# A change to a kernel

A Trainium2 kernel in raw Bass. Each change is traced through the code before it is run; then its result is given, and at the end why.

## The inputs

From the reference program:

~~~python
D_MODEL = 1024
BATCH = 1
SEQ = 512
DEPTH = 1
HEAD_DIM = 64
MIX_WIDTH = D_MODEL
DIFF_VDIM = 2 * HEAD_DIM
DIFF_HEADS = (MIX_WIDTH // 2) // DIFF_VDIM
SB_HEADS = (MIX_WIDTH // 2) // HEAD_DIM
DIFF_QK = DIFF_HEADS * 2 * HEAD_DIM
DIFF_V = DIFF_HEADS * DIFF_VDIM
SB_W = SB_HEADS * HEAD_DIM
IN_COLS = 2 * DIFF_QK + DIFF_V + 3 * SB_W
Q_BLOCK = 128
N_GROUPS = 4
EXPERTS_PER_GROUP = 8
TOP_K_IN_GROUP = 2
D_EXPERT = 256
N_MOD = 6
EPS = 1e-6
kernel_name = "hymba_diff_stickbreak_hmoe_block"
_drawn_inputs = setup_inputs
def setup_inputs(seed: int = 0) -> dict:
    key = jax.random.key(seed)
    ks = jax.random.split(key, 24)
    f32 = jnp.float32
    L, D, d = DEPTH, D_MODEL, HEAD_DIM
    G, E, F = N_GROUPS, EXPERTS_PER_GROUP, D_EXPERT
    nrm = lambda k, shape, s: jax.random.normal(k, shape, f32) * s
    return {
        "x": nrm(ks[0], (BATCH, SEQ, D), 1.0),
        "c": nrm(ks[1], (BATCH, D), 1.0),
        "w_ada": nrm(ks[2], (L, D, N_MOD * D), 0.5 * D ** -0.5),
        "b_ada": nrm(ks[3], (L, N_MOD * D), 0.02),
        "g_attn": 1.0 + nrm(ks[4], (L, D), 0.05),
        "w_in": nrm(ks[5], (L, D, IN_COLS), D ** -0.5),
        "q_norm_g": 1.0 + nrm(ks[6], (L, d), 0.05),
        "k_norm_g": 1.0 + nrm(ks[7], (L, d), 0.05),
        "lambda_q1": nrm(ks[8], (L, d), 0.1),
        "lambda_k1": nrm(ks[9], (L, d), 0.1),
        "lambda_q2": nrm(ks[10], (L, d), 0.1),
        "lambda_k2": nrm(ks[11], (L, d), 0.1),
        "diff_out_g": 1.0 + nrm(ks[12], (L, DIFF_VDIM), 0.05),
        "sb_out_g": 1.0 + nrm(ks[13], (L, d), 0.05),
        "w_out": nrm(ks[14], (L, MIX_WIDTH, D), MIX_WIDTH ** -0.5),
        "g_ffn": 1.0 + nrm(ks[15], (L, D), 0.05),
        "w_group": nrm(ks[16], (L, D, G), D ** -0.5),
        "b_group": nrm(ks[17], (L, G), 0.01),
        "w_erouter": nrm(ks[18], (L, G, D, E), D ** -0.5),
        "b_expert": nrm(ks[19], (L, G, E), 0.01),
        "w1": nrm(ks[20], (L, G, E, D, F), D ** -0.5),
        "w3": nrm(ks[21], (L, G, E, D, F), D ** -0.5),
        "w2": nrm(ks[22], (L, G, E, F, D), F ** -0.5),
    }
def setup_inputs(seed=0):
    import zlib
    import numpy as np
    out = dict(_drawn_inputs(seed))
    spreads = {}
    factors = {'g_attn': 3.439,
     'q_norm_g': 6.832,
     'k_norm_g': 7.317,
     'lambda_q1': 4.368,
     'lambda_k1': 8.0,
     'lambda_q2': 8.0,
     'diff_out_g': 5.338,
     'sb_out_g': 4.548,
     'g_ffn': 3.164,
     'b_group': 8.0,
     'b_expert': 8.0}
    for name, (base, spread) in spreads.items():
        noise = np.random.default_rng([zlib.crc32(name.encode()), seed]).standard_normal(out[name].shape)
        drawn = base * np.exp(spread * noise) if base else spread * noise
        out[name] = __import__('jax').numpy.asarray(drawn.astype(out[name].dtype))
    for name, factor in factors.items():
        out[name] = (out[name] * factor).astype(out[name].dtype)
    return out
~~~

## The kernel

This version passes the check below. Parts that the changes do not touch are left out, as marked.

~~~python
from contextlib import ExitStack
# ... lines 2 to 7 stand in the diff
ACT = mybir.ActivationFunctionType
X = mybir.AxisListType.X
P = 128
T = 512
D = 1024
NT = T // P
KD = D // P
HD = 64
DH = 4
# ... lines 17 to 19 left out
E = G * EG
# ... lines 21 to 24 left out
MAXOV = 2 * T // (C + 1)
NQ = E // 2
NQOV = (MAXOV + 1) // 2
# ... lines 28 to 34 left out
XT_BANK = (2, 3, 4, 5, 6, 7, 1, 2)
def plan_jobs():
    head = [("qk", n) for n in range(8)] + [("v", t, 0) for t in range(NT)] + [("gate", 0, 0), ("gate", 0, 1)]
    steps = {s: [] for s in range(20)}
    halves = [(job, part) for job in [("sq", n) for n in range(4)] + [("sk", n) for n in range(4)]
              + [("v", n, 1) for n in range(NT)] for part in range(2)]
    for s in range(16):
        for _ in range(2 if s < 8 else 1):
# ... lines 43 to 45 left out
    steps[9] += [(("gate", 1, 0), None), (("shift_router",), None)]
    steps[11].append((("gate", 1, 1), None))
    ended = {s: [job for job, part in steps[s] if part != 0] for s in range(20)}
    order = head + [job for s in range(20) for job in ended[s]]
    return head, steps, ended, {j: n for n, j in enumerate(order)}
# ... lines 51 to 55 left out
def plan_transposes():
# ... lines 57 to 61 left out
    return order, {w: n for n, w in enumerate(order)}
def plan_releases(job_no):
    freed, count = {}, [0, 0]
    for job, n in sorted(job_no.items(), key=lambda kv: kv[1]):
        if job[0] == "qk":
            freed[job] = ("qk", job[1] + 1)
# ... lines 68 to 71 left out
def hymba_block(nc, x, c, w_ada, b_ada, g_attn, w_in, q_norm_g, k_norm_g, lambda_q1, lambda_k1,
                lambda_q2, lambda_k2, diff_out_g, sb_out_g, w_out, g_ffn, w_group, b_group,
                w_erouter, b_expert, w1, w3, w2, out):
    head_jobs, step_parts, step_jobs, job_no = plan_jobs()
    job_at = {n: job for job, n in job_no.items()}
    T_order, T_no = plan_transposes()
    freed = plan_releases(job_no)
    xn_dram = nc.dram_tensor("xn_rows", (T, D), F32, kind="Internal").ap()
    y_dram = nc.dram_tensor("pair_rows", (2 * T, D), F32, kind="Internal").ap()
# ... lines 81 to 98 stand in the diff
        small = sb("small", [P, 296])
        router_row = sb("router_row", [1, 2, NR])
        tri_bf = sb("tri_bf", [P, P], BF16)
        ones_bf = sb("ones_bf", [P, P], BF16)
# ... lines 103 to 115 stand in the diff
        x2T = work[:, 2048:4096].rearrange("p (r k) -> p r k", r=2)
        onehot = work[:, 2048:3072].rearrange("p (c s) -> p c s", c=2 * NT)
        rows = work[:, 4096:6144].rearrange("p (r k) -> p r k", r=2)
        heT = work[:, 0:2048].rearrange("p (r k) -> p r k", r=2)
        ysb = work[:, 2048:4096].rearrange("p (r k) -> p r k", r=2)
        gact, ge_act = work[:, 6144:6144 + F], work[:, 6144 + F:6144 + 2 * F]
        rt = work[:, 6656:8192]
        geT = rt[:, 0:FC * P]
        hT_f = hT[:].rearrange("p a b -> p (a b)")
        qk_f = qkT[:].rearrange("p a b -> p (a b)")
        val_f = val[:].rearrange("p a b -> p (a b)")
        mix_f = mixT[:].rearrange("p a b -> p (a b)")
        slots = [
            (hT_f[:, 0:2048], hT_f[:, 2048:4096], stage[:, 2, 0:2048]),
            (qk_f[:, 0:2048], qk_f[:, 2048:4096], qk_f[:, 4096:6144]),
            (qk_f[:, 6144:8192], val_f[:, 0:2048], val_f[:, 2048:4096]),
            (stage[:, 0, 0:2048], stage[:, 0, 2048:4096], stage[:, 1, 0:2048]),
            (mix_f[:, 0:2048], mix_f[:, 2048:4096], stage[:, 1, 2048:4096]),
            (alibi[:].rearrange("p a b -> p (a b)"), obuf[:].rearrange("p a b -> p (a b)"), stage[:, 2, 2048:4096]),
        ]
# ... lines 136 to 143 stand in the diff
        def fin_pair(t):
            n = t * 2048
            return stage[:].rearrange("p a b -> p (a b)")[:, n:n + 2048].rearrange("p (k n) -> p k n", k=2)
        at = [0]
        def cols(n):
            at[0] += n
            return small[:, at[0] - n:at[0]]
# ... lines 151 to 153 left out
        mod = cols(32).rearrange("p (v k) -> p v k", v=4)
# ... lines 155 to 158 left out
        mx, nmx, lsum, rl = (cols(4).rearrange("p (r m) -> p r m", r=2) for _ in range(4))
# ... lines 160 to 167 left out
        banks = ctx.enter_context(nc.psum_tensor("banks", [P, 8, 512], F32))
        zps = [banks[:, 3 * r:3 * r + 3, :].rearrange("p b k -> p (b k)") for r in range(2)]
        x_in, c_in, params_in, gate_bias_in = sem("x_in"), sem("c_in"), sem("params_in"), sem("gate_bias_in")
        first_in = [sem(f"first_in{n}") for n in range(8)]
        mod_params_in = sem("mod_params_in")
        piece_in = [sem("piece_in0"), sem("piece_in1")]
        quarter_in = [sem("quarter_in0"), sem("quarter_in1")]
        scale_used = sem("scale_used")
        consts_ready, memset_ready = sem("consts_ready"), sem("memset_ready")
# ... lines 177 to 183 stand in the diff
        qk_act, qk_dve, v_ready = sem("qk_act"), sem("qk_dve"), sem("v_ready")
        alibi_ready, lam_ready = sem("alibi_ready"), sem("lam_ready")
        score_done, max_ready, exp_ready, prob_ready = (sem(n) for n in (
            "score_done", "max_ready", "exp_ready", "prob_ready"))
        T_done, probT_ready, pv_done = sem("T_done"), sem("probT_ready"), sem("pv_done")
        o_copied, o_sums, o_rstd, o_ready, oT_done, mix_ready = (sem(n) for n in (
            "o_copied", "o_sums", "o_rstd", "o_ready", "oT_done", "mix_ready"))
        z_done, ln_ready, soft_raw, soft_ready, tri_done, stick_raw, stick_ready, spv_done = (sem(n) for n in (
            "z_done", "ln_ready", "soft_raw", "soft_ready", "tri_done", "stick_raw", "stick_ready", "spv_done"))
        y_done, y_scaled, x2_ready = sem("y_done"), sem("y_scaled"), sem("x2_ready")
        xnb_ready, xn_stored, fT_done, x2T_ready, logits_done = (sem(n) for n in (
            "xnb_ready", "xn_stored", "fT_done", "x2T_ready", "logits_done"))
        wrA_ready, row_ready, gate_ready = sem("wrA_ready"), sem("row_ready"), sem("gate_ready")
        g_exp_in, g_exp, d_in, d_exp = sem("g_exp_in"), sem("g_exp"), sem("d_in"), sem("d_exp")
        masks_ready, rank_done, onehot_ready, table_done, table_ready = (sem(n) for n in (
            "masks_ready", "rank_done", "onehot_ready", "table_done", "table_ready"))
        plan_ready = sem("plan_ready")
        w1_in, w3_in, w2_in = ([sem(f"w{k}_in{n}") for n in range(R)] for k in (1, 3, 2))
        rows_in = [sem("rows_in0"), sem("rows_in1")]
        rows_zero = sem("rows_zero")
        eT_done, he_mul, heT_ready, h_done, silu_ready, ge_ready, geT_done, geT_ready, ye_done, ysb_ready = (
            sem(n) for n in ("eT_done", "he_mul", "heT_ready", "h_done", "silu_ready", "ge_ready", "geT_done",
                             "geT_ready", "ye_done", "ysb_ready"))
        y_stored = [sem("y_stored0"), sem("y_stored1")]
        pairs_in = [sem(f"pairs_in{n}") for n in range(NT)]
        fin_a, fin_b, fin_c, out_stored = sem("fin_a"), sem("fin_b"), sem("fin_c"), sem("out_stored")
        eps_ready, consts_dve, lam_exp = sem("eps_ready"), sem("consts_dve"), sem("lam_exp")
        act_chain, dve_chain, pool_chain = sem("act_chain"), sem("dve_chain"), sem("pool_chain")
# ... lines 212 to 221 left out
        def piece(n):
            w = stage[:, n % 2, :].rearrange("p (k n) -> p k n", k=KD if n < 6 else 4)
            return w, piece_in[n % 2], 16 * (n // 2 + 1)
        def quarter(v, i):
            n = 4 * (v - 2) + i
            w = stage[:, 2, (n % 2) * 2048:(n % 2 + 1) * 2048].rearrange("p (k n) -> p k n", k=2)
# ... lines 228 to 230 left out
        scale_w = [stage[:, 2, :].rearrange("p (k n) -> p k n", k=4),
                   stage[:, 1, :].rearrange("p (k n) -> p k n", k=4)]
# ... lines 233 to 242 left out
        for g in range(G):
            params.append((wr[:, :, G + g * EG:G + (g + 1) * EG], w_erouter[:, g].rearrange("l (p k) e -> (l p) k e", k=KD)))
        for n, v in enumerate((lambda_q1, lambda_k1, lambda_q2, lambda_k2)):
            params.append((lam_in[:, n, :], row(v)))
        for m in range(2):
            part = slice(m * HD, (m + 1) * HD)
            params.append((gqk[part, 0:1], q_norm_g.rearrange("l (p o) -> (l p) o", o=1)))
# ... lines 250 to 255 stand in the diff
        def _(sp):
            def ada_quarter(dst, v, i):
                sp.dma_start(dst[i // 2][:, 2 * (i % 2):2 * (i % 2) + 2, :],
                             ada_v[:, 2 * i:2 * i + 2, v * D:(v + 1) * D]).then_inc(first_in[4 * v + i], 16)
            sp.wait_ge(c_in, 16)
            for i in range(4):
                ada_quarter(shift_w, SHIFT_A, i)
# ... lines 263 to 265 left out
            for n in range(8):
                if n == 1:
                    sp.wait_ge(scale_used, KD)
                if n >= 2:
                    sp.wait_ge(job_done, job_no[IN_LAST[n - 2]] + 1)
                dst, arrived, _ = piece(n)
                src = in_v[:, :, n * 512:(n + 1) * 512] if n < 6 else out_v[:, 4 * (n - 6):4 * (n - 6) + 4, :]
                sp.dma_start(dst, src).then_inc(arrived, 16)
# ... lines 274 to 286 left out
            sp.wait_ge(job_done, job_no[("v", 3, 1)] + 1)
# ... lines 288 to 324 left out
        def _(pool):
            chain = [0]
            def link(ins):
                chain[0] += 1
                ins.then_inc(pool_chain, 1)
                pool.wait_ge(pool_chain, chain[0])
# ... lines 331 to 341 left out
            link(g.iota(ramp, pattern=[[-1, T]], base=3 * P, channel_multiplier=1))
            for h in range(DH):
                slope = 2.0 ** (-8.0 * (h + 1) / DH)
                link(g.tensor_scalar(alibi[:, h, :], ramp, -slope, None, ALU.mult))
                g.affine_select(out=alibi[:, h, :], in_=alibi[:, h, :], pattern=[[-1, T]], compare_op=ALU.is_ge,
                                fill=-1e30, base=3 * P, channel_multiplier=1).then_inc(alibi_ready, 1)
            link(g.iota(ramp[:, 0:P], pattern=[[1, P]], base=0, channel_multiplier=0))
            g.tensor_copy(slot_iota, ramp[:, 0:P]).then_inc(memset_ready, 1)
# ... lines 350 to 354 left out
            g.tensor_copy(rev, ints[:, 72:80]).then_inc(memset_ready, 1)
            link(g.iota(ints[:, 48:56], pattern=[[T, 2], [P, NT]], base=1, channel_multiplier=1))
            g.tensor_copy(pair_id, ints[:, 48:56]).then_inc(memset_ready, 1)
            for n, v in enumerate((GATE_A, GATE_F)):
                g.dma_start(gates[:, n, :], row(b_ada[:, v * D:(v + 1) * D])).then_inc(gate_bias_in, 16)
            for v in range(GATE_A, GATE_F + 1):
                for i in range(4):
# ... lines 362 to 367 stand in the diff
            def mask_tiles(v, r, ready):
                v0 = v[:, r, :]
                a = v0[:, 0:1024].rearrange("p (b k) -> p b k", b=2)[:, :, 0:P]
                g.affine_select(out=a, in_=a, pattern=[[0, 2], [1, P]], compare_op=ALU.is_gt, fill=0.0,
                                base=0, channel_multiplier=-1)
                a = v0[:, 896:1152].rearrange("p (b k) -> p b k", b=2)
# ... lines 374 to 382 left out
            for w in range(2 * NT - 1):
                pool.wait_ge(y_scaled, w + 1)
                xh = xr[:, w // 2, (w % 2) * 512:(w % 2) * 512 + 512]
                g.tensor_tensor(xh, xh, obuf[:, w % 2, :], ALU.add).then_inc(x2_ready, 1)
# ... lines 387 to 390 left out
            def gather(q, r):
                g.indirect_dma_start(rows[:, r, :], None, xn_dram,
                                     bass.IndirectOffsetOnAxis(ap=tables[:, 0, q:q + 1], axis=0),
                                     bounds_check=T - 1, oob_is_err=False).then_inc(rows_in[r], 16)
            def scatter(q, r):
                g.indirect_dma_start(y_dram, bass.IndirectOffsetOnAxis(ap=tables[:, 1, q:q + 1], axis=0),
                                     ysb[:, r, :], None,
                                     bounds_check=2 * T - 1, oob_is_err=False).then_inc(y_stored[r], 16)
# ... lines 399 to 417 left out
        def _(act):
            chain = [0]
            def link(ins):
                chain[0] += 1
                ins.then_inc(act_chain, 1)
                act.wait_ge(act_chain, chain[0])
# ... lines 424 to 429 left out
            for dst, src in params:
                act.dma_start(dst, src).then_inc(params_in, 16)
# ... lines 432 to 434 left out
            for t in range(NT):
                link(a.activation(hT_f[:, 0:D], xr[:, t, :], ACT.Square, accum_out=ssx[:, t:t + 1]))
            link(a.activation(rx, ssx, ACT.Ln, bias=eps, scale=1.0 / D))
            link(a.activation(rx, rx, ACT.Exp, scale=-0.5))
            for t in range(NT):
                a.activation(xn[:, t, :].rearrange("p (k j) -> p k j", k=KD),
# ... lines 441 to 457 stand in the diff
                    act.wait_ge(qk_dve, n - 1)
                link(a.activation(rqk[:, n % 2, :], banks[:, 2 + n % 2, :], ACT.Ln, bias=eps, scale=1.0 / HD))
                a.activation(rqk[:, n % 2, :], rqk[:, n % 2, :], ACT.Exp, scale=-0.5).then_inc(rqk_ready, 1)
            def job_evac(job):
                n = job_no[job]
                src = banks[:, n % 2, :]
                if job[0] == "v":
                    act.wait_ge(job_done, n + 1)
                    a.activation(val[:, job[1], job[2] * 512:job[2] * 512 + 512], src, ACT.Copy).then_inc(bank_free[n % 2], 1)
                elif job[0] == "sq":
                    act.wait_ge(job_done, n + 1)
                    a.activation(qkT[:, 8 + job[1], :], src, ACT.Copy, scale=HD ** -0.5).then_inc(bank_free[n % 2], 1)
                elif job[0] == "sk":
# ... lines 471 to 479 stand in the diff
            def exp_unit(u):
                h, i = u // NT, u % NT
                act.wait_ge(max_ready, u + 1)
                for m in range(2):
                    v = prob[:, u % 2, m, 0:(i + 1) * P]
                    ins = a.activation(v, v, ACT.Exp, bias=nmx[:, u % 2, m:m + 1], accum_out=lsum[:, u % 2, m:m + 1])
                ins.then_inc(exp_ready, 1)
            def probT_evac(u):
# ... lines 488 to 491 left out
                a.activation(probT[:, u % 2, 0:(i + 1) * P], banks[:, 6, 0:(i + 1) * P], ACT.Copy).then_inc(probT_ready, 1)
            def out_rstd(f):
                n = 4 if f < DH else 8
                act.wait_ge(o_sums, f + 1)
                link(a.activation(ro[:, f % 2, 0:n], sso[:, f % 2, 0:n], ACT.Ln, bias=eps, scale=n / 512.0))
                a.activation(ro[:, f % 2, 0:n], ro[:, f % 2, 0:n], ACT.Exp, scale=-0.5).then_inc(o_rstd, 1)
            def mix_evac(f):
                act.wait_ge(T_done, T_no[("fin", f)] + 1)
                if f == DH:
                    act.wait_ge(job_done, job_no[("gate", 1, 1)] + 1)
                a.activation(mixT[:, f, :], banks[:, 6, :], ACT.Copy,
                             scale=out_g[:, f // DH:f // DH + 1]).then_inc(mix_ready, 1)
            def softplus_parts(n):
# ... lines 505 to 509 left out
                link(a.activation(v, v, ACT.Exp, scale=-1.0))
                a.activation(v, v, ACT.Ln, bias=1.0).then_inc(ln_ready, 1)
# ... lines 512 to 539 left out
            for t in range(NT):
                act.wait_ge(x2_ready, 2 * t + 2)
                link(a.activation(obuf[:, 2:4, :].rearrange("p a b -> p (a b)"), xr[:, t, :], ACT.Square,
                                  accum_out=ss2[:, t:t + 1]))
                link(a.activation(r2[:, t:t + 1], ss2[:, t:t + 1], ACT.Ln, bias=eps, scale=1.0 / D))
                link(a.activation(r2[:, t:t + 1], r2[:, t:t + 1], ACT.Exp, scale=-0.5))
                if t >= 2:
                    act.wait_ge(xn_stored, 16 * t)
                a.activation(xnb[:, t % 2, :].rearrange("p (k j) -> p k j", k=KD),
                             xr[:, t, :].rearrange("p (j k) -> p k j", k=KD), ACT.Copy,
                             scale=r2[:, t:t + 1]).then_inc(xnb_ready, 1)
# ... lines 551 to 557 left out
            def gate_pair(n):
# ... lines 559 to 561 left out
                a.activation(geT, banks[:, 3, 0:FC * P], ACT.Copy).then_inc(geT_ready, 1)
# ... lines 563 to 569 left out
            for t in range(NT):
                act.wait_ge(pairs_in[t], 16)
                a.activation(fin_pair(t)[:, 1, :], fin_pair(t)[:, 1, :], ACT.Copy,
                             scale=wpair[:, 1, t:t + 1]).then_inc(fin_a, 1)
        @block.vector
        def _(dve):
            chain = [0]
            def link(ins):
                chain[0] += 1
                ins.then_inc(dve_chain, 1)
                dve.wait_ge(dve_chain, chain[0])
            v = nc.vector
            def accumulate(dst, src, k, first):
                s = cs[:, k:k + 1]
                if first:
                    return v.tensor_scalar(dst, src, s, None, ALU.mult)
                return v.scalar_tensor_tensor(out=dst, in0=src, scalar=s, in1=dst, op0=ALU.mult, op1=ALU.add)
# ... lines 587 to 597 left out
            v.memset(halves[0:HD, 0:HD], 1.0).then_inc(consts_dve, 1)
            v.memset(halves[HD:P, HD:P], 1.0).then_inc(consts_dve, 1)
# ... lines 600 to 602 left out
            def ada_quarter(vec, i):
                if i == 0 and vec in (2, 3):
                    dve.wait_ge(col_a, 1)
                if i == 0 and vec == 4:
                    dve.wait_ge(job_done, job_no[("gate", 0, 1)] + 1)
                if i == 0 and vec == 5:
                    dve.wait_ge(job_done, job_no[("col", 2)] + 1)
                n, src, arrived, value = quarter(vec, i)
                dve.wait_ge(arrived, value)
                link(accumulate(acc[:, vec % 2, :], src[:, 0, :], 2 * i, i == 0))
                accumulate(acc[:, vec % 2, :], src[:, 1, :], 2 * i + 1, False).then_inc(ada_used, 1)
                dve.wait_ge(ada_used, n + 1)
            dve.wait_ge(mod_params_in, 32)
            dve.wait_ge(col_a, 1)
            v.tensor_tensor(mod[:, 0, :], banks[:, 0, 0:8], b_col[:, 0, :], ALU.add)
            link(v.tensor_tensor(mod[:, 1, :], banks[:, 0, 8:16], b_col[:, 1, :], ALU.add))
# ... lines 619 to 631 stand in the diff
            link(v.tensor_scalar(gqk[:, 0:1], gqk[:, 0:1], HD ** -0.5, None, ALU.mult))
            link(v.tensor_scalar(out_g[:, 0:1], out_g[:, 0:1], 1.0 - LAMBDA_INIT, None, ALU.mult))
            dve.wait_ge(lam_exp, 1)
# ... lines 635 to 650 stand in the diff
                src = banks[:, n % 2, :]
                if job[0] == "gate":
                    dve.wait_ge(gate_bias_in, 32)
                    dve.wait_ge(job_done, n + 1)
                    dst = gates[:, job[1], job[2] * 512:job[2] * 512 + 512]
                    v.tensor_tensor(dst, src, dst, ALU.add).then_inc(bank_free[n % 2], 1)
                elif job[0] == "col":
                    dve.wait_ge(job_done, n + 1)
                    w = job[1]
                    v.tensor_tensor(mod[:, w, :], src[:, 0:8], b_col[:, w, :], ALU.add).then_inc(bank_free[n % 2], 1)
                    dve.wait_ge(bank_free[n % 2], freed[job][1])
                    if w == 3:
                        link(v.scalar_tensor_tensor(out=mod[:, 3, :], in0=mod[:, 3, :], scalar=1.0,
                                                    in1=g_col[:, 1, :], op0=ALU.add, op1=ALU.mult))
                        v.tensor_tensor(wrA[:], wr[:], mod[:, 3, :].unsqueeze(2).to_broadcast([P, KD, NR]),
                                        ALU.mult).then_inc(wrA_ready, 1)
                elif job[0] == "shift_router":
                    dve.wait_ge(job_done, n + 1)
                    v.tensor_tensor(router_row[0:1, 1, :], src[0:1, 0:NR], router_row[0:1, 0, :],
                                    ALU.add).then_inc(bank_free[n % 2], 1)
            for job in head_jobs:
                job_evac(job)
            def max_unit(u):
# ... lines 674 to 680 left out
                for m in range(2):
                    ins = v.tensor_tensor_reduce(out=prob[:, u % 2, m, 0:W], in0=banks[:, 2 + 2 * (u % 2) + m, 0:W],
                                                 in1=alibi[:, h, T - W:T], scale=1.0, scalar=-3e38,
                                                 op0=ALU.add, op1=ALU.max, accum_out=mx[:, u % 2, m:m + 1])
                link(ins)
                v.tensor_scalar(nmx[:, u % 2, :], mx[:, u % 2, :], -1.0, None, ALU.mult).then_inc(max_ready, 1)
            def combine_unit(u):
# ... lines 688 to 691 left out
                link(v.tensor_scalar(rl[:, u % 2, 1:2], rl[:, u % 2, 1:2], neglam, None, ALU.mult))
                p0, p1 = prob[:, u % 2, 0, 0:W], prob[:, u % 2, 1, 0:W]
                link(v.tensor_scalar(p1, p1, rl[:, u % 2, 1:2], None, ALU.mult))
                v.scalar_tensor_tensor(out=p0, in0=p0, scalar=rl[:, u % 2, 0:1], in1=p1,
                                       op0=ALU.mult, op1=ALU.add).then_inc(prob_ready, 1)
            def out_sums(f):
# ... lines 698 to 702 left out
                o = obuf[:, f % 2, :]
# ... lines 704 to 707 left out
                sq = obuf[:, 2 + f % 2, :]
                link(v.tensor_tensor(sq, o, o, ALU.mult))
                v.tensor_reduce(sso[:, f % 2, 0:n], sq.rearrange("p (g w) -> p g w", g=n), X,
                                ALU.add).then_inc(o_sums, 1)
            def out_scale(f):
# ... lines 713 to 715 left out
                v.tensor_tensor(obuf[:, 2 + f % 2, :].rearrange("p (g w) -> p g w", g=n),
                                obuf[:, f % 2, :].rearrange("p (g w) -> p g w", g=n),
                                ro[:, f % 2, 0:n].unsqueeze(2).to_broadcast([P, n, w]), ALU.mult).then_inc(o_ready, 1)
            def softplus(n):
                dve.wait_ge(ln_ready, n + 1)
                v.scalar_tensor_tensor(out=soft[:, n % 2, :], in0=zps[n % 2][:, 0:ZCOLS], scalar=0.0,
                                       in1=soft[:, n % 2, :], op0=ALU.max, op1=ALU.add).then_inc(soft_raw, 1)
# ... lines 723 to 748 left out
            for w in range(2 * NT):
# ... lines 750 to 754 left out
                v.tensor_tensor(obuf[:, w % 2, :], banks[:, w % 5, :], gates[:, 0, (w % 2) * 512:(w % 2) * 512 + 512],
                                ALU.mult).then_inc(y_scaled, 1)
# ... lines 757 to 761 left out
            v.tensor_tensor(xh, xh, obuf[:, (2 * NT - 1) % 2, :], ALU.add).then_inc(x2_ready, 1)
# ... lines 763 to 804 left out
            v.tensor_tensor(ge, lg[:, :, 0:G], b3(kmax, G), ALU.subtract).then_inc(g_exp_in, 1)
# ... lines 806 to 812 left out
            v.tensor_tensor(dlt, kmax, m1, ALU.subtract).then_inc(d_in, 1)
# ... lines 814 to 818 left out
            v.tensor_tensor(masks[:, 2, :, :], masks[:, 0, :, :], masks[:, 1, :, :], ALU.add).then_inc(masks_ready, 1)
# ... lines 820 to 851 left out
            v.tensor_tensor(hot_col, hot_col, pair_id.unsqueeze(2).to_broadcast([P, 2 * NT, NCOL]),
                            ALU.mult).then_inc(onehot_ready, 1)
# ... lines 854 to 861 left out
            v.tensor_tensor(tables[:, 0, :], found, free, ALU.add).then_inc(table_ready, 1)
            dve.wait_ge(table_ready, 1)
            over = rt[0:1, 0:2 * NQOV * E].rearrange("p (b e) -> p b e", e=E)
            nover = sel[0:1, 0, 0:2 * NQOV]
            link(v.tensor_tensor(over, incl[0:1, :].unsqueeze(1).to_broadcast([1, 2 * NQOV, E]),
                                 b_iota[0:1, :].unsqueeze(2).to_broadcast([1, 2 * NQOV, E]), ALU.is_le))
            link(v.tensor_reduce(nover, over, X, ALU.add))
            link(v.tensor_scalar(plan[0:1, 0:2 * NQOV], nover, float(E - 1), None, ALU.min))
            last = plan[0:1, 2 * NQOV:2 * NQOV + 1]
            link(v.tensor_scalar(last, incl[0:1, E - 1:E], 1.0, None, ALU.add))
            v.tensor_scalar(last, last, 1, None, ALU.logical_shift_right).then_inc(plan_ready, 1)
            dve.wait_ge(g_exp, 1)
            link(v.tensor_reduce(gsum, ge, X, ALU.add))
            link(v.reciprocal(ggate, gsum))
            dve.wait_ge(d_exp, 1)
            link(v.tensor_scalar(den, dlt, 1.0, None, ALU.add))
            link(v.reciprocal(den, den))
            link(v.tensor_tensor(wpair[:, 0, :], den, ggate, ALU.mult))
            link(v.tensor_tensor(wpair[:, 1, :], wpair[:, 0, :], dlt, ALU.mult))
            def modulate(n, r):
                dve.wait_ge(eT_done, n)
                dst = heT[:, r, :].rearrange("p (k t) -> p k t", k=KD)
                src = banks[:, 0:2, :].rearrange("p b (k t) -> p (b k) t", t=P)
                v.tensor_tensor(dst, src, mod[:, 3, :].unsqueeze(2).to_broadcast([P, KD, P]), ALU.mult).then_inc(he_mul, 1)
                dve.wait_ge(he_mul, n)
                v.tensor_tensor(dst, dst, mod[:, 2, :].unsqueeze(2).to_broadcast([P, KD, P]), ALU.add).then_inc(heT_ready, 1)
            def gated(n):
                dve.wait_ge(silu_ready, n)
                v.tensor_tensor(ge_act, gact, banks[:, 2, F:2 * F], ALU.mult).then_inc(ge_ready, 1)
            def y_evac(n, r):
                dve.wait_ge(ye_done, n)
                v.tensor_tensor(ysb[:, r, :], banks[:, 4 + 2 * r:6 + 2 * r, :].rearrange("p b k -> p (b k)"),
                                gates[:, 1, :], ALU.mult).then_inc(ysb_ready, 1)
# ... lines 895 to 917 left out
            for t in range(NT):
                dve.wait_ge(pairs_in[t], 16)
                v.scalar_tensor_tensor(out=xr[:, t, :], in0=fin_pair(t)[:, 0, :], scalar=wpair[:, 0, t:t + 1],
                                       in1=xr[:, t, :], op0=ALU.mult, op1=ALU.add).then_inc(fin_b, 1)
                dve.wait_ge(fin_b, t + 1)
                dve.wait_ge(fin_a, t + 1)
                v.tensor_tensor(xr[:, t, :], xr[:, t, :], fin_pair(t)[:, 1, :], ALU.add).then_inc(fin_c, 1)
        @block.tensor
        def _(pe):
            mm = nc.tensor.matmul
            pe.wait_ge(consts_ready, 4)
            pe.wait_ge(consts_dve, 5)
            def x_T(k):
                for t in range(NT):
                    ins = nc.tensor.transpose(banks[:, XT_BANK[k], t * P:(t + 1) * P], xn[:, t, k * P:(k + 1) * P], ident)
                ins.then_inc(xT_done, 1)
            def column_sums(v, used):
                pe.wait_ge(used, KD)
                for k in range(KD):
                    ins = mm(banks[:, 0, 8 * v + k:8 * v + k + 1],
                             acc[:, v, :].rearrange("p (j k) -> p k j", k=KD)[:, k, :], ones[:, 0:1],
                             start=(v + k == 0), stop=True, skip_group_check=True)
                return ins
            column_sums(0, shift_used)
            pe.wait_ge(xn_ready, NT)
# ... lines 943 to 952 stand in the diff
            def run(job, part=None):
                ks = range(KD) if part is None else range(part * KD // 2, (part + 1) * KD // 2)
                n = job_no[job]
                bank = banks[:, n % 2, :]
                if n >= 2 and part != 1:
                    wait_freed(job_at[n - 2])
                kind = job[0]
                if kind in ("qk", "sq", "sk"):
                    n_in, ch = {"qk": (job[1] // 4, job[1] % 4), "sq": (3, job[1]), "sk": (4, job[1])}[kind]
                    w, arrived, value = piece(n_in)
                    pe.wait_ge(arrived, value)
                    for k in ks:
                        ins = mm(bank, w[:, k, ch * P:(ch + 1) * P], hT[:, k, :], start=(k == 0), stop=(k == KD - 1))
                elif kind == "v":
                    w, arrived, value = piece(2 if job[2] == 0 else 5)
                    pe.wait_ge(arrived, value)
                    for k in ks:
                        ins = mm(bank, hT[:, k, job[1] * P:(job[1] + 1) * P], w[:, k, :], start=(k == 0), stop=(k == KD - 1))
                elif kind == "gate":
                    v = 2 if job[1] == 0 else 5
                    pe.wait_ge(ada_used, 4 * (v - 1))
                    ins = mm(bank, ones, acc[:, v % 2, job[2] * 512:job[2] * 512 + 512], start=True, stop=True)
                elif kind == "col":
                    v = job[1] + 1
                    pe.wait_ge(ada_used, 4 * (v - 1))
                    for k in range(KD):
                        ins = mm(bank[:, k:k + 1], acc[:, v % 2, :].rearrange("p (j k) -> p k j", k=KD)[:, k, :],
                                 ones[:, 0:1], start=(k == 0), stop=True, skip_group_check=True)
                elif kind == "shift_router":
                    wait_freed(("col", 2))
                    for k in range(KD):
                        ins = mm(bank[0:1, 0:NR], mod[:, 2, k:k + 1], wr[:, k, :], start=(k == 0), stop=(k == KD - 1))
                if part != 0:
                    ins.then_inc(job_done, 1)
            def qk_norm(n):
                pe.wait_ge(sq_ready, n + 1)
# ... lines 989 to 996 stand in the diff
                h, i = u // NT, u % NT
                W = (i + 1) * P
                if u == 0:
                    pe.wait_ge(qk_dve, 8)
                    pe.wait_ge(rqk_ready, 8)
                if u >= 2:
                    pe.wait_ge(max_ready, u - 1)
                for m in range(2):
                    q = qkT[m * HD:(m + 1) * HD, h, i * P:(i + 1) * P]
                    k = qkT[m * HD:(m + 1) * HD, 4 + h, 0:W]
                    ins = mm(banks[:, 2 + 2 * (u % 2) + m, 0:W], q, k, start=True, stop=True)
# ... lines 1008 to 1019 left out
            def pv(u):
# ... lines 1021 to 1027 left out
                for kb in range(i + 1):
                    ins = mm(banks[:, 7, i * P:(i + 1) * P], probT[:, u % 2, kb * P:(kb + 1) * P],
# ... lines 1030 to 1032 left out
            def fin_T(f):
                pe.wait_ge(o_ready, f + 1)
                T_free(T_no[("fin", f)])
                o = obuf[:, 2 + f % 2, :]
# ... lines 1037 to 1039 left out
            def stick_scores(n):
                pair, s = n // 2, n % 2
                if n == 0:
                    wait_freed(job_at[len(job_no) - 2])
                    wait_freed(job_at[len(job_no) - 1])
# ... lines 1045 to 1049 left out
                for kb in (0, 1, 3, 2):
                    W = T - kb * P
                    k = qkT[s * HD:(s + 1) * HD, 12 + pair, kb * P:(kb + 1) * P]
                    q = qkT[s * HD:(s + 1) * HD, 8 + pair, kb * P:T]
                    ins = mm(zps[n % 2][:, ZOFF[kb]:ZOFF[kb] + W], k, q, start=(kb != 3), stop=True,
                             skip_group_check=True)
                ins.then_inc(z_done, 1)
            def stick_sums(n):
                pe.wait_ge(soft_ready, n + 1)
                for kb in range(NT):
                    for j in range(kb, NT):
                        W = T - j * P
                        o = ZOFF[kb] + (j - kb) * P
                        ins = mm(zps[n % 2][:, o:o + W], negtri if j == kb else negones,
                                 soft[:, n % 2, ZOFF[j]:ZOFF[j] + W], start=False, stop=True, skip_group_check=True)
                ins.then_inc(tri_done, 1)
            def stick_pv(n):
# ... lines 1067 to 1070 left out
                for i in range(NT):
                    for kb in range(i + 1):
                        o = ZOFF[kb] + (i - kb) * P
                        ins = mm(banks[:, 7, i * P + s * HD:i * P + (s + 1) * HD], stick[:, n % 2, o:o + P],
# ... lines 1075 to 1077 left out
            def out_proj(w, ks=range(KD)):
                t, half = w // 2, w % 2
                if ks[0] == 0:
                    if w == 0:
                        for n in (6, 7):
                            _, arrived, value = piece(n)
                            pe.wait_ge(arrived, value)
# ... lines 1085 to 1172 left out
            def expert_T(n, arrived, r):
                pe.wait_ge(arrived[0], arrived[1])
# ... lines 1175 to 1180 left out
            def expert_h(n, place, value, r):
                pe.wait_ge(heT_ready, n)
                for up, arrived, ws in ((0, w1_in, w1s), (1, w3_in, w3s)):
                    pe.wait_ge(arrived[place], value)
# ... lines 1185 to 1195 left out
            def expert_y(n, n_free, place, value, r):
                pe.wait_ge(geT_ready, n)
                pe.wait_ge(w2_in[place], value)
# ... lines 1199 to 1249 left out
~~~

## The check

Each version is built for the chip and then run in the instruction-level simulator with its race detector on. The run must end, and the outputs must be finite and agree with the reference within bounds. A version can fail by a data race, a semaphore race, a deadlock, NaN or inf, wrong values, a read of memory that it has not written, or a refusal by the build. The simulator fills memory that was never written with NaN and refuses most reads of bytes that still belong to an earlier tile. The race detector takes semaphore waits and drains, with what follows from them, as order. Queue order serves between TensorE's matmuls and transposes, except in the row-tile case below; on another engine it does not order a compute instruction's write after an earlier compute instruction's read, whatever the distance. It also counts as data races, when nothing orders them, two engines on one PSUM bank and 32-partition quadrant, reads included; two matmuls from different row tiles of one tiling mode into one bank and quadrant; and two Pool instructions in which different Q7 cores both read or both write the same 16 partitions, the cores being counted from each operand's start partition. A wait on an engine's compute instruction covers its earlier compute instructions. Most reads of SBUF or PSUM bytes last written under another tensor's name are refused, padding included.

## Change 1, to the kernel above

~~~diff
--- before.py
+++ after.py
@@ -2,6 +2,7 @@
 import concourse.bass as bass
 from concourse import mybir
 F32 = mybir.dt.float32
+F32R = mybir.dt.float32r
 BF16 = mybir.dt.bfloat16
 I32 = mybir.dt.int32
 ALU = mybir.AluOpType
@@ -81,18 +82,24 @@
     with ExitStack() as ctx:
         def sb(name, shape, dt=F32):
             return ctx.enter_context(nc.sbuf_tensor(name, shape, dt))
+        placed = {}
+        def placed_sb(name, shape):
+            placed[name] = (nc.sbuf_base + 31) // 32 * 32
+            return sb(name, shape)
+        def rounded(name, shape, over, column=0):
+            return nc.alloc_sbuf_tensor_at(name, shape, F32R, offset=placed[over] + 4 * column)
         def sem(name):
             return ctx.enter_context(nc.semaphore(name))
         xr = sb("xr", [P, NT, D])
-        stage = sb("stage", [P, 3, 4096])
+        stage = placed_sb("stage", [P, 3, 4096])
         hT = sb("hT", [P, KD, T])
-        qkT = sb("qkT", [P, 16, T])
+        qkT = placed_sb("qkT", [P, 16, T])
         val = sb("val", [P, NT, 1024])
-        mixT = sb("mixT", [P, KD, T])
+        mixT = placed_sb("mixT", [P, KD, T])
         gates = sb("gates", [P, 2, D])
         alibi = sb("alibi", [P, DH, T])
-        work = sb("work", [P, 8192])
-        obuf = sb("obuf", [P, 4, T])
+        work = placed_sb("work", [P, 8192])
+        obuf = placed_sb("obuf", [P, 4, T])
         consts = sb("consts", [P, 6, P])
         wr = sb("wr", [P, KD, NR])
         wrA = sb("wrA", [P, KD, NR])
@@ -103,13 +110,19 @@
         tables = sb("tables", [P, 2, NCOL], I32)
         ints = sb("ints", [P, 96], I32)
         plan = sb("plan", [1, 2 * NQOV + 2], I32)
+        hT_hi = rounded("hT_hi", [P, KD, T], "qkT", 8 * T)
+        hT_lo_parts = [rounded("hT_lo0", [P, 4, T], "mixT"), rounded("hT_lo1", [P, 4, T], "obuf")]
+        w_hi = rounded("w_hi", [P, KD, 512], "work", 4096)
+        w_lo_parts = rounded("w_lo", [P, 2, 4096], "stage")
+        def hT_lo(k):
+            return hT_lo_parts[k // 4][:, k % 4, :]
         ident, negtri, negones, ones, halves, slot_iota = (consts[:, n, :] for n in range(6))
         acc = mixT[:, 4:8, :].rearrange("p (v a) t -> p v (a t)", v=2)
         xn = qkT[:, 0:8, :].rearrange("p (t a) c -> p t (a c)", t=NT)
         prob = work[:, 0:2048].rearrange("p (r m k) -> p r m k", r=2, m=2)
         probT = work[:, 2048:3072].rearrange("p (r k) -> p r k", r=2)
         sqb = work[:, 3072:4096].rearrange("p (r k) -> p r k", r=2)
-        rqk = work[:, 4096:5120].rearrange("p (r k) -> p r k", r=2)
+        rqk = work[:, 0:1024].rearrange("p (r k) -> p r k", r=2)
         soft = work[:, 3072:3072 + 2 * ZCOLS].rearrange("p (r k) -> p r k", r=2)
         stick = work[:, 5632:5632 + 2 * ZCOLS].rearrange("p (r k) -> p r k", r=2)
         xnb = work[:, 0:2048].rearrange("p (r k) -> p r k", r=2)
@@ -136,8 +149,8 @@
         w1s = [s[0].rearrange("p (k f) -> p k f", k=KD) for s in slots]
         w3s = [s[1].rearrange("p (k f) -> p k f", k=KD) for s in slots]
         w2s = [s[2].rearrange("p (f n) -> p f n", f=FC) for s in slots]
-        ramp = work[:, 7168:7680].bitcast(I32)
-        lam_in = work[:, 7936:8192].rearrange("p (v d) -> p v d", v=4)
+        ramp = work[:, 1280:1792].bitcast(I32)
+        lam_in = work[:, 1024:1280].rearrange("p (v d) -> p v d", v=4)
         masks = rt[:, 1200:1392].bitcast(BF16).rearrange("p (k t e) -> p k t e", k=3, t=NT)
         exp_g = rt[:, 1400:1416]
         exp_d = rt[:, 1416:1420]
@@ -177,7 +190,8 @@
         silu_c, shift_used, ada_used = sem("silu_c"), sem("shift_used"), sem("ada_used")
         col_a, mod_a = sem("col_a"), sem("mod_a")
         xn_ready, xT_done = sem("xn_ready"), sem("xT_done")
-        hT_act, hT_dve = sem("hT_act"), sem("hT_dve")
+        hT_raw, hT_hi_ready, hT_lo_dve, hT_lo_pool = (sem(n) for n in ("hT_raw", "hT_hi_ready", "hT_lo_dve", "hT_lo_pool"))
+        w_hi_ready, w_split_dve, w_split_pool = sem("w_hi_ready"), sem("w_split_dve"), sem("w_split_pool")
         job_done = sem("job_done")
         bank_free = [sem("bank_free0"), sem("bank_free1")]
         qk_raw, sq_ready, norm_done, rqk_ready = sem("qk_raw"), sem("sq_ready"), sem("norm_done"), sem("rqk_ready")
@@ -250,6 +264,12 @@
             params.append((gqk[part, 1:2], k_norm_g.rearrange("l (p o) -> (l p) o", o=1)))
             params.append((out_g[part, 1:2], sb_out_g.rearrange("l (p o) -> (l p) o", o=1)))
         N_PARAMS = len(params)
+        def split_chunk(n):
+            raw, arrived, value = piece(n // 4)
+            lo = w_lo_parts[:, (n // 4) % 2, :].rearrange("p (k n) -> p k n", k=KD)
+            part = slice((n % 4) * P, (n % 4 + 1) * P)
+            return raw[:, :, part], w_hi[:, :, part], lo[:, :, part], arrived, value
+        POOL_SPLITS = 3
         IN_LAST = {0: ("qk", 3), 1: ("qk", 7), 2: ("v", 3, 0), 3: ("sq", 3), 4: ("sk", 3), 5: ("v", 3, 1)}
         block = ctx.enter_context(nc.Block())
         @block.sync
@@ -362,6 +382,18 @@
                     n, dst, arrived, _ = quarter(v, i)
                     if n == 0:
                         pool.wait_ge(scale_used, KD // 2)
+                    if n == 2:
+                        for j in range(POOL_SPLITS):
+                            raw, hi, lo, arr, value = split_chunk(j)
+                            pool.wait_ge(arr, value)
+                            link(g.tensor_copy(hi, raw))
+                            g.tensor_tensor(lo, raw, hi.bitcast(F32), ALU.subtract).then_inc(w_split_pool, 1)
+                            if j == 0:
+                                for k in range(1, KD, 2):
+                                    pool.wait_ge(hT_raw, k + 1)
+                                    pool.wait_ge(hT_hi_ready, k + 1)
+                                    g.tensor_tensor(hT_lo(k), hT[:, k, :], hT_hi[:, k, :].bitcast(F32),
+                                                    ALU.subtract).then_inc(hT_lo_pool, 1)
                     if n >= 2:
                         pool.wait_ge(ada_used, n - 1)
                     g.dma_start(dst, ada_v[:, 2 * i:2 * i + 2, v * D:(v + 1) * D]).then_inc(arrived, 16)
@@ -441,17 +473,25 @@
                              xr[:, t, :].rearrange("p (j k) -> p k j", k=KD), ACT.Copy,
                              scale=rx[:, t:t + 1]).then_inc(xn_ready, 1)
             act.wait_ge(mod_a, 1)
-            for k in range(1, KD, 2):
+            for k in range(KD):
                 act.wait_ge(xT_done, k + 1)
                 a.activation(hT[:, k, :], banks[:, XT_BANK[k], :], ACT.Identity,
-                             bias=mod[:, 0, k:k + 1], scale=mod[:, 1, k:k + 1]).then_inc(hT_act, 1)
+                             bias=mod[:, 0, k:k + 1], scale=mod[:, 1, k:k + 1]).then_inc(hT_raw, 1)
+            def w_round(n):
+                raw, hi, _, arrived, value = split_chunk(n)
+                act.wait_ge(arrived, value)
+                if n >= 4:
+                    act.wait_ge(job_done, n - 3)
+                a.activation(hi, raw, ACT.Copy).then_inc(w_hi_ready, 1)
             act.wait_ge(lam_ready, 1)
             a.activation(lam[:, 2:4], lam[:, 0:2], ACT.Exp).then_inc(lam_exp, 1)
-            def qk_square(n):
-                act.wait_ge(qk_raw, n + 1)
+            def qk_evac(n):
+                act.wait_ge(job_done, n + 1)
                 if n >= 2:
                     act.wait_ge(norm_done, n - 1)
-                a.activation(sqb[:, n % 2, :], qkT[:, n, :], ACT.Square).then_inc(sq_ready, 1)
+                src = banks[:, job_no[("qk", n)] % 2, :]
+                a.activation(sqb[:, n % 2, :], src, ACT.Square).then_inc(sq_ready, 1)
+                a.activation(qkT[:, n, :], src, ACT.Copy).then_inc(qk_raw, 1)
             def qk_rstd(n):
                 act.wait_ge(norm_done, n + 1)
                 if n >= 2:
@@ -471,9 +511,11 @@
                     act.wait_ge(job_done, n + 1)
                     a.activation(qkT[:, 12 + job[1], :], src, ACT.Copy).then_inc(bank_free[n % 2], 1)
             for n in range(8):
-                qk_square(n)
+                w_round(n + POOL_SPLITS)
+                qk_evac(n)
                 if n >= 1:
                     qk_rstd(n - 1)
+            w_round(11)
             qk_rstd(7)
             for job in head_jobs:
                 job_evac(job)
@@ -619,13 +661,16 @@
             v.scalar_tensor_tensor(out=mod[:, 1, :], in0=mod[:, 1, :], scalar=1.0, in1=g_col[:, 0, :],
                                    op0=ALU.add, op1=ALU.mult).then_inc(mod_a, 1)
             dve.wait_ge(mod_a, 1)
-            for k in range(0, KD, 2):
-                dve.wait_ge(xT_done, k + 1)
-                v.tensor_scalar(hT[:, k, :], banks[:, XT_BANK[k], :], mod[:, 1, k:k + 1], mod[:, 0, k:k + 1],
-                                ALU.mult, ALU.add).then_inc(hT_dve, 1)
+            for k in range(KD):
+                dve.wait_ge(hT_raw, k + 1)
+                v.tensor_copy(hT_hi[:, k, :], hT[:, k, :]).then_inc(hT_hi_ready, 1)
+                if k % 2 == 0:
+                    dve.wait_ge(hT_hi_ready, k + 1)
+                    v.tensor_tensor(hT_lo(k), hT[:, k, :], hT_hi[:, k, :].bitcast(F32),
+                                    ALU.subtract).then_inc(hT_lo_dve, 1)
             dve.wait_ge(params_in, 16 * N_PARAMS)
             for m in range(2):
-                ins = v.tensor_tensor_reduce(out=obuf[:, m, 0:HD], in0=lam_in[:, 2 * m, :], in1=lam_in[:, 2 * m + 1, :],
+                ins = v.tensor_tensor_reduce(out=work[:, 2048 + m * HD:2048 + (m + 1) * HD], in0=lam_in[:, 2 * m, :], in1=lam_in[:, 2 * m + 1, :],
                                              scale=1.0, scalar=0.0, op0=ALU.mult, op1=ALU.add,
                                              accum_out=lam[:, m:m + 1])
             ins.then_inc(lam_ready, 1)
@@ -635,16 +680,20 @@
             link(v.tensor_tensor(neglam, lam[:, 3:4], lam[:, 2:3], ALU.subtract))
             link(v.tensor_scalar(neglam, neglam, -LAMBDA_INIT, None, ALU.add))
             def qk_scale(n):
+                dve.wait_ge(qk_raw, n + 1)
                 dve.wait_ge(rqk_ready, n + 1)
                 v.scalar_tensor_tensor(out=qkT[:, n, :], in0=qkT[:, n, :], scalar=gqk[:, n // 4:n // 4 + 1],
                                        in1=rqk[:, n % 2, :], op0=ALU.mult, op1=ALU.mult).then_inc(qk_dve, 1)
+            def w_rest(n):
+                raw, hi, lo, _, _ = split_chunk(n)
+                dve.wait_ge(w_hi_ready, n - POOL_SPLITS + 1)
+                v.tensor_tensor(lo, raw, hi.bitcast(F32), ALU.subtract).then_inc(w_split_dve, 1)
             for n in range(8):
-                b = job_no[("qk", n)] % 2
-                dve.wait_ge(job_done, n + 1)
-                v.tensor_copy(qkT[:, n, :], banks[:, b, :]).then_inc(qk_raw, 1)
+                w_rest(n + POOL_SPLITS)
                 if n >= 1:
                     qk_scale(n - 1)
                 ada_quarter(GATE_A + n // 4, n % 4)
+            w_rest(11)
             qk_scale(7)
             def job_evac(job):
                 n = job_no[job]
@@ -943,10 +992,9 @@
             for k in range(KD - 1):
                 x_T(k)
             column_sums(1, scale_used).then_inc(col_a, 1)
-            pe.wait_ge(hT_dve, 1)
+            pe.wait_ge(hT_raw, 1)
+            pe.wait_ge(hT_hi_ready, 1)
             x_T(KD - 1)
-            pe.wait_ge(hT_act, KD // 2)
-            pe.wait_ge(hT_dve, KD // 2)
             def wait_freed(job):
                 which, value = freed[job]
                 pe.wait_ge(qk_raw if which == "qk" else bank_free[which], value)
@@ -989,8 +1037,35 @@
                 if n >= 2:
                     pe.wait_ge(rqk_ready, n - 1)
                 mm(banks[:, 2 + n % 2, :], halves, sqb[:, n % 2, :], start=True, stop=True).then_inc(norm_done, 1)
+            def run_split(job):
+                n = job_no[job]
+                bank = banks[:, n % 2, :]
+                if n >= 2:
+                    wait_freed(job_at[n - 2])
+                if n < POOL_SPLITS:
+                    pe.wait_ge(w_split_pool, n + 1)
+                else:
+                    pe.wait_ge(w_split_dve, (n if n < 8 else 11) - POOL_SPLITS + 1)
+                lo = w_lo_parts[:, (2 if n >= 8 else n // 4) % 2, :].rearrange("p (k n) -> p k n", k=KD)
+                for k in range(KD):
+                    if n == 0:
+                        pe.wait_ge(hT_lo_pool if k % 2 else hT_lo_dve, k // 2 + 1)
+                    if job[0] == "qk":
+                        part = slice((n % 4) * P, (n % 4 + 1) * P)
+                        products = [(w_hi[:, k, part], hT_hi[:, k, :]), (w_hi[:, k, part], hT_lo(k)),
+                                    (lo[:, k, part], hT_hi[:, k, :])]
+                    else:
+                        part = slice(job[1] * P, (job[1] + 1) * P)
+                        products = [(hT_hi[:, k, part], w_hi[:, k, :]), (hT_hi[:, k, part], lo[:, k, :]),
+                                    (hT_lo(k)[:, part], w_hi[:, k, :])]
+                    for m, (still, moving) in enumerate(products):
+                        ins = mm(bank, still, moving, start=(k + m == 0), stop=(k == KD - 1 and m == 2))
+                ins.then_inc(job_done, 1)
             for i, job in enumerate(head_jobs):
-                run(job)
+                if job[0] == "gate":
+                    run(job)
+                else:
+                    run_split(job)
                 if 1 <= i <= 8:
                     qk_norm(i - 1)
             def scores(u):
~~~

### Trace

1. Hunks in order.
- `F32R` added.
- `placed_sb` records offsets of `stage`, `qkT`, `mixT`, `work`, `obuf`; `rounded` allocates a new named tensor at such an offset.
- New F32R tensors: `hT_hi` over `qkT` rows 8..15; `hT_lo0` over `mixT` rows 0..3; `hT_lo1` over all of `obuf`; `w_hi` over `work[:, 4096:8192]`; `w_lo` over `stage[:, 0:2]`. `rqk` moves to `work[:, 0:1024]`.
- `ramp` moves to `work` 1280:1792, `lam_in` to 1024:1280.
- Semaphores `hT_act`, `hT_dve` replaced by `hT_raw`, `hT_hi_ready`, `hT_lo_dve`, `hT_lo_pool`; `w_hi_ready`, `w_split_dve`, `w_split_pool` added.
- `split_chunk`, `POOL_SPLITS = 3`.
- Pool splits chunks 0..2 and writes odd `hT_lo`.
- ScalarE evacuates all 8 `hT` rows, gains `w_round`; `qk_evac` reads banks 0/1 and writes `sqb`, `qkT`.
- ScalarE loop: `w_round(3..11)`.
- VectorE writes `hT_hi`, even `hT_lo`; lambda scratch moves to `work` 2048:2176.
- VectorE: `w_rest(3..11)`, its PSUM copy removed.
- TensorE: new waits before `x_T(7)`, waits `hT_act >= 4`, `hT_dve >= 4` removed.
- `run_split` replaces `run` for jobs 0..11.

2. Offsets. `placed[name]` rounds `nc.sbuf_base` up to 32 bytes. `xr` is 16384 bytes per partition, `stage` 49152, `hT` 16384, `qkT` 32768; all are multiples of 32. No new space is taken. Starts are 4-byte aligned, as the Trainium skill, "SBUF — State Buffer", requires for 4-byte elements.

3. Operands. Pool's `tensor_copy(hi, raw)` and `tensor_tensor` touch SBUF only, all from partition 0. The `link` after the copy orders `hi` before its read. The matmuls take F32R on both sides, K=128, N=512, one bank. Whether an engine output may be float32r, the Trainium skill does not say; this stays a build risk, not a finding.

4. `hT` chain. ScalarE writes `hT[:, k]` after `xT_done >= k+1`, incrementing `hT_raw`. `x_T(7)` writes bank `XT_BANK[7] = 2`, which `XT_BANK[0]` also is; `pe.wait_ge(hT_raw, 1)` orders it after ScalarE's read. VectorE no longer reads those banks. `hT_hi` lies over `qkT` rows 8..15 while `xn` holds rows 0..7, so they are disjoint. VectorE waits `hT_raw >= k+1`, then `hT_hi_ready >= k+1` before the subtraction for k = 0, 2, 4, 6. Pool waits both for k = 1, 3, 5, 7. Job 0 waits `hT_lo_dve` 1, `hT_lo_pool` 1, … up to 4 and 4. `hT_lo_pool >= 4` follows `hT_raw >= 8`, so the removed waits are replaced, also for later `run` jobs that read `hT`.

5. `qk_evac(n)`. Job n done, bank n%2 read twice by ScalarE alone. `wait_freed` for job n+2 waits `qk_raw >= n+1`, on the later of the two instructions, which covers the Square. `qkT[:, n]` overwrites `xn`; the transposes precede job n on TensorE and `job_done` covers them. `qk_scale` gained `qk_raw >= n+1`. Bank 0 column sums: VectorE read them before `mod_a`, which precedes `hT_raw` and so job 0.

6. `w_hi` reuse. Chunk n uses columns (n%4)·128. `w_round(4)` waits `job_done >= 1` (job 0 read part 0); `w_round(7)` waits 4; `w_round(8)` waits 5 (job 4, part 0); `w_round(11)` waits 8 (job 7, part 3). The earlier subtraction that read `hi` precedes that job through `w_split_*`. Jobs 8..11 wait `w_split_dve >= 9`, the count of `w_rest(3..11)`.

7. Deadlock. `w_round(8)` needs piece 2, whose DMA waits `job_done >= 4`; ScalarE reaches it at loop n=5, after `qk_evac(4)`, so job 3 is long done. Job 3 needs `w_rest(3)`, first in VectorE's loop, needing `w_round(3)`, first in ScalarE's. `ada_quarter` at n=0 waits `col_a` and quarters 0, 1, issued by Pool before the `n == 2` block. Quarter 2 follows Pool's splits, which need only piece 0 and `hT_hi_ready`. `qk_rstd(n-1)` needs `qk_norm(n-1)`, issued right after job n. No cycle shows.

8. In-place split. `lo` for piece p is `w_lo[:, p%2]`, the same bytes as `raw = stage[:, p%2]`, same layout. `w_rest` reads `raw` and writes `lo` element for element in one instruction. Is a byte read as `stage` after being written as `w_lo`? Each chunk's columns are read by the copy first and by the subtraction once; chunks are disjoint. The next DMA into the slot waits `job_no[IN_LAST[n-2]] + 1`: piece 2 after job 3, piece 3 after job 7, piece 4 after job 11. These rewrite the full 4096 columns as `stage`. `scale_w[1]` in `stage[:, 1]` is consumed before piece 1 (`scale_used >= KD`).

9. Names on the aliased bytes after the head.
- `qkT` rows 8..15: written whole by the `sq`/`sk` evacuations, jobs after 11, under `job_done >= n+1`.
- `mixT` rows 0..3: `mix_evac` writes a whole row after `T_done`, later on TensorE than job 11. `acc` is rows 4..7, untouched.
- `obuf`: `out_sums` reads `o = obuf[:, f%2]`; its fill is in left-out lines. The passing code had written only 64 columns of rows 0, 1 early, so the rest must be filled before reading. `sq` rows are written whole.
- `work[:, 4096:8192]`: `soft`, `stick` use offsets `ZOFF`; `zps` spans `0:ZCOLS` and `softplus` reads `soft[:, n%2, :]` whole; its first writer is left out. `rows` is `work` 4096:6144, gathered with `oob_is_err=False`, with `rows_zero` presumably tied to a fill left out. Formerly never-written bytes could mostly not be read, but bytes holding old `rqk`, `ramp` or `lam_in` under the name `work` could. Most such stale reads would now be refused; the printed lines show none.

10. Moved scratch. `rqk` 0:1024, `lam_in` 1024:1280, `ramp` 1280:1792 now lie inside `prob` (0:2048). `max_unit(0)` writes `prob[:, 0]` columns 0.. and 512.., after `scores(0)`, which waits `qk_dve >= 8` and `rqk_ready >= 8`; the wait that links `max_unit` to `score_done` is left out. `lam_in` was read by VectorE itself; `lam_exp` follows `lam_ready` and VectorE waits on it. `ramp`: Pool's last read is `g.tensor_copy(slot_iota, ramp[:, 0:P])`, before its splits; `w_split_pool >= 1` covers it, reaches TensorE at job 0, and so precedes `prob[:, 1]` writes. The lambda scratch at 2048:2176 is later `probT`, written by ScalarE, which waited `lam_ready`. `accum_out` scratch regions for m=0, 1 are disjoint.

11. `hT_lo1` against earlier `obuf` use: the only early writer was the lambda scratch, now moved. `w_hi` against earlier users of `work` 4096+: `rqk`, `ramp`, `lam_in` all moved; other early users are not printed. `shift_w` placement is left out.

12. Values. Three products hi·hi, hi·lo, lo·hi per k, `start` only at k+m=0, omit only lo·lo. `hi + lo` reproduces the value up to the rounding of `lo`. For `v` jobs `lo` uses slot `2 % 2 = 0`, piece 2's slot. The Square now reads PSUM, same values.

13. Weighing. No printed access lacks an order, counts match, and no cycle appears. The riskiest new access is `w_round` overwriting `w_hi` under running matmuls, closed by `act.wait_ge(job_done, n - 3)`. Remaining risks are a build refusal over float32r outputs and a read under a foreign name in omitted lines. The forecast is a pass.

Verdict before the run: it passes the check (chance of passing: 62 in 100).

### Result

The version passed the check.

## Why change 1 passed

A near version failed with a data race:

~~~text
PsumBankConflict: PSUM bank conflict (core 0): DVE READ(banks) and the earlier Activation READ(banks) both use PSUM bank 2, partitions 0-31, and nothing orders them: the earlier instruction is Activation instruction #35 and engine DVE is only synchronized with Activation instructions through #34.
Prior Instruction I-732 : ACT Activation wait:S[xT_done]>=1 out=[dt.float32@hT_set:[[4096, 128], [1, 512]]] in=[dt.float32@banks_set+1024:[[4096, 128], [1, 512]], dt.float32@small_set+64:[[296, 128], [1, 1]], dt.float32@small_set+72:[[296, 128], [1, 1]], 0] func=ActivationFunctionType.Identity  update:S[hT_raw]++1
[cut]
~~~

From that version to this one:

~~~diff
--- before.py
+++ after.py
@@ -663,9 +663,7 @@
             dve.wait_ge(mod_a, 1)
             for k in range(KD):
-                dve.wait_ge(xT_done, k + 1)
-                v.tensor_scalar(hT_hi[:, k, :], banks[:, XT_BANK[k], :], mod[:, 1, k:k + 1], mod[:, 0, k:k + 1],
-                                ALU.mult, ALU.add).then_inc(hT_hi_ready, 1)
+                dve.wait_ge(hT_raw, k + 1)
+                v.tensor_copy(hT_hi[:, k, :], hT[:, k, :]).then_inc(hT_hi_ready, 1)
                 if k % 2 == 0:
-                    dve.wait_ge(hT_raw, k + 1)
                     dve.wait_ge(hT_hi_ready, k + 1)
                     v.tensor_tensor(hT_lo(k), hT[:, k, :], hT_hi[:, k, :].bitcast(F32),
~~~

The weakest place was the evacuation of the transposed `xn` from PSUM. Before the change the two engines split it by `k`: VectorE took even `k` (banks 2, 4, 6, 1), ScalarE odd `k` (banks 3, 5, 7, 2). The change makes ScalarE read all eight, so VectorE has to stay off those banks or be ordered against ScalarE's reads. It stays off them: `dve.wait_ge(hT_raw, k + 1)` and `v.tensor_copy(hT_hi[:, k, :], hT[:, k, :])` build `hT_hi` from SBUF.

The near version built `hT_hi` with a `tensor_scalar` from `banks[:, XT_BANK[k], :]`, waiting only on `xT_done >= k + 1`, the condition that also releases ScalarE. Its `hT_raw` wait came after that read, and only for even `k`. The message names I-732, the Identity activation with `xT_done>=1` reading `banks_set+1024`, which is 2 × 512, bank 2 = `XT_BANK[0]`. The VectorE instruction is cut from the message, but it is the `k = 0` `tensor_scalar`: the message has VectorE synchronized with ScalarE only through #34, before the instruction that raises `hT_raw` to 1, and the other read of bank 2 in that loop, `k = 7`, follows `hT_raw >= 7`.

The rule comes from the message and agrees with the Trainium skill, "PSUM — Partial Sum Buffer": two engines on one bank and quadrant at once collide, read against read included, and colliding readers mostly get wrong data.

The reuse of bank 2 by `x_T(KD - 1)` is ordered by `pe.wait_ge(hT_raw, 1)`. Behaviour of the float32r writes on a chip: not run.

The trace in hindsight. Step 4 decided it with "VectorE no longer reads those banks", though step 13 ranked the `w_hi` reuse as riskiest. Step 7 has two false phrases, both harmless. "at n=0 waits `col_a` and quarters 0, 1": that call has `i = 0` and waits on one quarter; quarter 1 comes at n=1. "need only piece 0 and `hT_hi_ready`": Pool also waits `hT_raw >= k + 1`. Steps 9, 10 and 11 rested on left-out lines, and step 9 guessed at `rows_zero`. The result settles that the build accepts float32r engine outputs and that the simulator met no read under a foreign name that it refuses.

To carry over. When a PSUM evacuation split between ScalarE and VectorE is rearranged, list bank by bank which engines read it. Two engines that read one bank and quadrant, released by the same TensorE increment, are not ordered against each other by it; the second can read the SBUF copy or wait on the first engine's increment.
